# A change to a kernel

A Trainium2 kernel in Tile for eight cores. Each change is traced through the code before it is run; then its result is given, and at the end why.

## The inputs

From the reference program:

~~~python
D_MODEL = 1024
BATCH = 1
SEQ = 1024
DEPTH = 2
HEAD_DIM = 64
A_HEADS = 4
A_QK = 2 * HEAD_DIM
A_V = 2 * HEAD_DIM
A_WIDTH = A_HEADS * A_V
B_HEADS = 8
B_DIM = HEAD_DIM
B_WIDTH = B_HEADS * B_DIM
DILATED_BRANCHES = ((128, 1), (512, 4), (2048, 16))
ATTN_BLOCK = 128
EVEN_IN = 2 * A_HEADS * A_QK + A_WIDTH + 3 * B_WIDTH
C_HEADS = 4
C_DK = D_MODEL // 2 // C_HEADS
C_DV = D_MODEL // C_HEADS
C_GATE_RANK = 16
C_TAU = 16.0
C_CHUNK = 64
ODD_IN = 2 * C_HEADS * C_DK + 2 * C_HEADS * C_DV + C_GATE_RANK
FFN_HIDDEN = -(-8 * D_MODEL // (3 * 256)) * 256
N_EVEN = (DEPTH + 1) // 2
N_ODD = DEPTH // 2
EPS = 1e-6
kernel_name = "hybrid_diffattn_dilated_gla_block"
f32 = jnp.float32
_drawn_inputs = setup_float32
def setup_float32(seed: int = 0) -> dict:
    key = jax.random.key(0)
    ks = jax.random.split(key, 20)
    def w(k, shape, fan_in, gain=1.0):
        return jax.random.normal(k, shape, f32) * (gain * fan_in ** -0.5)
    return {
        "x": jax.random.normal(ks[0], (BATCH, SEQ, D_MODEL), f32),
        "c": jax.random.normal(ks[1], (BATCH, D_MODEL), f32),
        "ada_w": w(ks[2], (DEPTH, D_MODEL, 6 * D_MODEL), D_MODEL, 0.5),
        "ada_b": 0.01 * jax.random.normal(ks[3], (DEPTH, 6 * D_MODEL), f32),
        "norm_g": 1.0 + 0.02 * jax.random.normal(ks[4], (DEPTH, 4, D_MODEL), f32),
        "ev_w_in": w(ks[5], (N_EVEN, D_MODEL, EVEN_IN), D_MODEL),
        "ev_lambda": 0.1 * jax.random.normal(ks[6], (N_EVEN, 4, HEAD_DIM), f32),
        "ev_subln_g": 1.0 + 0.02 * jax.random.normal(ks[7], (N_EVEN, A_V), f32),
        "ev_w_out": w(ks[8], (N_EVEN, A_WIDTH + B_WIDTH, D_MODEL), A_WIDTH + B_WIDTH),
        "od_w_in": w(ks[9], (N_ODD, D_MODEL, ODD_IN), D_MODEL),
        "od_w_g2": w(ks[10], (N_ODD, C_GATE_RANK, C_HEADS * C_DK), C_GATE_RANK),
        "od_b_g2": 0.1 * jax.random.normal(ks[11], (N_ODD, C_HEADS * C_DK), f32),
        "od_head_g": 1.0 + 0.02 * jax.random.normal(ks[12], (N_ODD, C_DV), f32),
        "od_w_out": w(ks[13], (N_ODD, C_HEADS * C_DV, D_MODEL), C_HEADS * C_DV),
        "ffn_w_gate": w(ks[14], (DEPTH, D_MODEL, FFN_HIDDEN), D_MODEL),
        "ffn_w_up": w(ks[15], (DEPTH, D_MODEL, FFN_HIDDEN), D_MODEL),
        "ffn_w_down": w(ks[16], (DEPTH, FFN_HIDDEN, D_MODEL), FFN_HIDDEN),
    }
def setup_float32(seed=0):
    import zlib
    import numpy as np
    out = dict(_drawn_inputs(seed))
    spreads = {}
    factors = {}
    for name, (base, spread) in spreads.items():
        noise = np.random.default_rng([zlib.crc32(name.encode()), seed]).standard_normal(out[name].shape)
        drawn = base * np.exp(spread * noise) if base else spread * noise
        out[name] = __import__('jax').numpy.asarray(drawn.astype(out[name].dtype))
    for name, factor in factors.items():
        out[name] = (out[name] * factor).astype(out[name].dtype)
    return out
def setup_inputs():
    return {k: jnp.asarray(v).astype(jnp.bfloat16) for k, v in setup_float32(0).items()}
~~~

## The kernel

This version passes the check below. Parts that the changes do not touch are left out, as marked.

~~~python
import functools
import math
import numpy as np
from concourse import bass, mybir
from concourse.libnrt import (
    TRN2_NUM_CORES_PER_NODE,
    PhysicalAddress,
    get_dma_mask_from_physical,
    logical_to_physical_core_id,
)
from concourse.kernels.custom_comms.operand import DstId, remote_transfer
NODE = TRN2_NUM_CORES_PER_NODE
BF = mybir.dt.bfloat16
F32 = mybir.dt.float32
ACT = mybir.ActivationFunctionType
ALU = mybir.AluOpType
AX = mybir.AxisListType
GR = [list(range(8))]
EPS = 1e-6
D = 1024
# ... lines 21 to 26 stand in the diff
        "ffn_w_gate": (None, None, "hbm"),
        "ffn_w_up": (None, None, "hbm"),
        "ffn_w_down": (None, "hbm", None),
        "od_w_out": (None, "hbm", None),
        "od_w_g2": (None, None, "hbm"),
        "od_b_g2": (None, "hbm"),
# ... lines 33 to 36 left out
def arms(tc):
    n = NODE if phys_of(0) == phys_of(1) else 4 * NODE
    for arm in tc.SwitchCoreId([mybir.EngineType.Pool], n=n):
        ph = phys_of(arm.node_id_4 & 1)
        lg = arm.logical % NODE
        base = lg - lg % 8
        yield lg % 8, ph[lg], [ph[base + i] for i in range(8)]
def sends(sem, ps, items, per):
    taken = 0
    out = []
    for pd, dst, src in sorted(items, key=lambda it: bin(get_dma_mask_from_physical(ps, it[0])).count("1")):
        free = get_dma_mask_from_physical(ps, pd) & ~taken
        mine = [e for e in range(16) if free >> e & 1][:per]
        assert len(mine) == per
        m = sum(1 << e for e in mine)
        taken |= m
        pa = PhysicalAddress.from_phys(pd)
        out.append(remote_transfer(dst_ids=[DstId(rid=pa.rid, pnc=pa.pnc)], dma_engine_mask=m,
                                   remote_sem=sem, src=src, dst=dst))
    return out
def exchange(tc, shared, plan_of, total, per):
    with tc.collective(replica_groups=GR, shared_outs=shared, sems=1, alternate_barrier_sems=True) as cc:
        for r, ps, ph in arms(tc):
            items = [(ph[q], dst, src) for q, dst, src in plan_of(r)]
            cc.remote_dma_fused(sends(cc.sems[0].sem, ps, items, per))
        cc.wait_inc(cc.sems[0], total, acquire=shared)
def bcast(tc, dst, src, **kw):
    with tc.collective(replica_groups=GR, shared_outs=[dst], sems=1) as cc:
        inc = cc.remote_dma_broadcast_einops(dst, src, remote_sem=cc.sems[0], **kw)
        cc.wait_inc(cc.sems[0], inc, acquire=[dst])
def const_arrays():
    i = np.arange(128)[:, None]
    rel = np.arange(1024)[None, :] - 896
    d = i - rel
    n = ((d >= 0) & (d <= 128)).astype(np.float64) + ((d >= 0) & (d <= 512) & (d % 4 == 0)) + ((d >= 0) & (d % 16 == 0))
    mb = np.where(n > 0, np.log(np.maximum(n, 1)), NEG).astype(np.float32)
    core = np.zeros((8, 8), np.float32)
    for r in range(8):
        core[r, 0] = -(2.0 ** (-2.0 * (r // 2 + 1)))
# ... lines 76 to 81 stand in the diff
    same = (t // 64) == (c // 64)
    tl, cl = t % 64, c % 64
    u[:, 0] = np.where(same, (tl <= cl).astype(float) - (tl <= 31).astype(float), 0.0)
    u[:, 1] = np.where(c < 64, (t > c) & (t < 64), (t >= 64) & (t <= c))
    u[:, 2] = t <= c
    u[:, 3] = t > c
# ... lines 88 to 91 left out
def kernel(tc, ins, outs):
# ... lines 93 to 95 left out
    V, S, G, T = nc.vector, nc.scalar, nc.gpsimd, nc.tensor
# ... lines 97 to 103 left out
    par = pid % 2
    from contextlib import ExitStack
    with ExitStack() as es:
        pp = es.enter_context(tc.sbuf_pool(name="persist", bufs=1))
        ps = es.enter_context(tc.psum_pool(name="psum", bufs=1))
        def PA(name, dt=F32):
            return ps.tile([128, 1024], F32, name=name, tag="A", bufs=2)
        def PB(name, shape=(128, 512), dt=F32):
            return ps.tile(list(shape), dt, name=name, tag="B", bufs=4)
        def load(dst, src, eng=None):
            return (eng or nc.sync).dma_start(out=dst, in_=src)
        ident_f = pp.tile([128, 128], F32, name="ident_f")
        ident = pp.tile([128, 128], BF, name="ident")
# ... lines 117 to 123 stand in the diff
        wu0 = pp.tile([128, 8, HID], BF, name="wu", tag="wu")
        wd0 = pp.tile([128, MT, D], BF, name="wd", tag="wd")
        x_f = pp.tile([128, D], F32, name="x_f")
        x_b = pp.tile([128, D], BF, name="x_b")
        t_row = pp.tile([128, D], F32, name="t_row")
        A_row = [pp.tile([128, D], BF, name=f"A_row{i}") for i in range(2)]
        junk = pp.tile([128, D], BF, name="junk")
        diag = pp.tile([128, 128], BF, name="diag")
# ... lines 132 to 139 stand in the diff
            V.tensor_copy(dst[0:1], dep[0:1])
        def rstd2(ssq, name):
            b_ = pp.tile([128, 1], F32, name=name + "b", tag="rs_b", bufs=2)
            r = pp.tile([128, 1], F32, name=name, tag="rs_r", bufs=2)
            S.activation(b_[:], ssq[:, 1:2], ACT.Identity, scale=1.0 / D, bias=epst[:, 0:1])
            S.activation(r[:], ssq[:, 0:1], ACT.Ln, scale=1.0 / D, bias=b_[:, 0:1])
            S.activation(r[:], r[:], ACT.Exp, scale=-0.5)
# ... lines 147 to 160 left out
        def post_norm(yh, arow, name, stats=True):
            ssq = pp.tile([128, 2], F32, name=name + "ssq", tag="ssq2", bufs=2)
            hs = [slice(0, 512), slice(512, 1024)]
# ... lines 164 to 168 left out
            ssx = pp.tile([128, 2], F32, name=name + "ssx", tag="ssx", bufs=2)
            for h in range(2):
                V.scalar_tensor_tensor(x_b[:, hs[h]], t_row[:, hs[h]], r[:, 0:1], x_f[:, hs[h]], ALU.mult, ALU.add)
                if stats:
                    S.activation(junk[:, hs[h]], x_b[:, hs[h]], ACT.Square, accum_out=ssx[:, h:h + 1])
            state["r"] = r
            return ssx
# ... lines 176 to 194 stand in the diff
                acts.append(act)
                for m0 in range(0, MT, 4):
                    m1 = min(m0 + 4, MT)
                    w = (m1 - m0) * 128
                    pg = PB(f"pg{layer}{hi}{m0}")
                    pu = PB(f"pu{layer}{hi}{m0}")
                    for wt, pt in ((g, pg), (u, pu)):
                        for m in range(m0, m1):
                            for k in range(8):
                                T.matmul(pt[:, (m - m0) * 128:(m - m0 + 1) * 128], wt[:, k, m * 128:(m + 1) * 128], h[:, k, :], start=k == 0, stop=k == 7)
# ... lines 205 to 211 stand in the diff
                pd = []
                for n in range(2):
                    p = PB(f"pd{layer}{hi}{n}")
                    for m in range(MT):
                        T.matmul(p[:], acts[hi][:, m, :], d[:, m, n * 512:(n + 1) * 512], start=m == 0, stop=m == MT - 1 and hi == 1)
                    pd.append(p)
                    if hi:
                        (S.copy if n else V.tensor_copy)(dsend[:, n * 512:(n + 1) * 512], p[:])
                if hi:
                    exchange(tc, [drecv[:]], lambda r: [(r ^ 1, drecv[:], dsend[:])], 16, 16)
            for n in range(2):
                T.matmul(pd[n][:], ident[:], drecv[:, n * 512:(n + 1) * 512], start=False, stop=True)
            return post_norm(pd, arow, f"pf{layer}", not last)
        p1 = es.enter_context(ExitStack())
        q1 = p1.enter_context(tc.sbuf_pool(name="ph1", bufs=1))
# ... lines 227 to 247 left out
        for o, base, wd_ in ((0, 0 + pid * 64, 64), (64, 1536 + pid * 64, 64), (128, 512 + pid * 64, 64),
                             (192, 2048 + pid * 64, 64), (256, 1024 + hd2, 128), (385, 2560 + pid * 64, 64)):
            load(wq[:, :, o:o + wd_], win[:, :, bass.ds(base, wd_)])
        TB = q1.tile([128, 1024], F32, name="TB")
        TA = q1.tile([128, 1024], F32, name="TA")
        load(TB[:], mb_d[:, :])
        lamr = q1.tile([128, 4, 64], BF, name="lamr")
# ... lines 255 to 261 left out
        lp = q1.tile([128, 2, 64], F32, name="lp")
        ls = q1.tile([128, 2], F32, name="ls")
        nlam = q1.tile([128, 1], F32, name="nlam")
# ... lines 265 to 269 left out
        G.affine_select(out=TA[:], in_=TA[:], pattern=[[-1, 1024]], compare_op=ALU.is_ge, fill=NEG, base=896, channel_multiplier=1)
# ... lines 271 to 316 left out
        shb = q1.tile([128, 8], BF, name="shb")
# ... lines 318 to 334 left out
        qT = q1.tile([128, 1024], BF, name="qT")
        kT = q1.tile([128, 1024], BF, name="kT")
        vs = q1.tile([128, 8, 193], BF, name="vs")
        for n in range(2):
# ... lines 339 to 343 left out
            for t in range(4 * n, 4 * n + 4, 2):
                p = PB(f"vp{t}", (128, 2, 193))
                for i in range(2):
                    for k in range(8):
                        T.matmul(p[:, i, :], h1T[:, k, (t + i) * 128:(t + i + 1) * 128], wqs[:, k, 256:449], start=k == 0, stop=k == 7)
                V.tensor_tensor(vs[:, t:t + 2, :], p[:], vb[:].unsqueeze(1).to_broadcast([128, 2, 193]), ALU.add)
        V.tensor_copy(x_f[:], x_b[:])
        V.tensor_copy(U4[:], U4f[:])
        wo0 = q1.tile([128, 8, D], BF, name="wo0")
# ... lines 353 to 391 stand in the diff
        def make_row(l, which, dst):
# ... lines 393 to 425 stand in the diff
        G.tensor_copy(yb[:, 4:8, :].rearrange("p a (b c) -> p (a b) c", b=2), o_recv[:, :, 128:192])
        V.scalar_tensor_tensor(ya[:], o_recv[:, 1::2, 0:128], nlam[:, 0:1], o_recv[:, 0::2, 0:128], ALU.mult, ALU.add)
        for h in range(4):
            S.activation(junk[:, 0:128], ya[:, h, :], ACT.Square, accum_out=s4[:, h:h + 1])
        S.activation(s4[:], s4[:], ACT.Ln, scale=1.0 / 128, bias=epst[:, 0:1])
        S.activation(s4[:], s4[:], ACT.Exp, scale=-0.5)
# ... lines 432 to 441 left out
        py = [PB(f"py{n}") for n in range(2)]
# ... lines 443 to 445 left out
        ssx = post_norm(py, A_row[0], "pa0")
        x_update()
        p1.close()
        q2 = es.enter_context(tc.sbuf_pool(name="ph2", bufs=1, reuse_waits="tile"))
        od = q2.tile([128, 8, 1552], BF, name="od")
        wo1 = q2.tile([128, 4, D], BF, name="wo1")
# ... lines 452 to 639 stand in the diff
~~~

## The check

Each version is built for the chip and then run in the instruction-level simulator with its race detector on. The run must end, and the outputs must be finite and agree with the reference within bounds. A version can fail by a data race, a semaphore race, a deadlock, NaN or inf, wrong values, a read of memory that it has not written, or a refusal by the build. The simulator fills memory that was never written with NaN and refuses most reads of bytes that still belong to an earlier tile. Tile gives a tile its slot at its first write; tiles of one tag take their slots in the order in which the code first writes them, while other ready work may be reordered; a deadlock over slots is found when the kernel is built.

## Change 1, to the kernel above

~~~diff
--- before.py
+++ after.py
@@ -21,6 +21,8 @@
 HID = 1408
 MT = HID // 128
 NEG = -1.0e30
+EXP_SET = "natural_log_exp_and_others"
+SILU_SET = "silu_and_others"
 LAM_INIT = 0.8 - 0.6 * math.exp(0.0)
 def input_shard_spec():
     return {
@@ -76,6 +78,8 @@
         core[r, 1] = -(2.0 ** (-1.0 * (r + 1)))
         for q in range(3):
             core[r, 2 + q] = 1.0 if q < r // 2 else 0.0
+        core[r, 5] = r % 2
+        core[r, 6] = 1 - r % 2
     t = np.arange(128)[:, None]
     c = np.arange(128)[None, :]
     u = np.zeros((128, 4, 128), np.float32)
@@ -117,7 +121,6 @@
         tri = pp.tile([128, 128], F32, name="tri")
         U4 = pp.tile([128, 512], BF, name="U4")
         core = pp.tile([128, 8], F32, name="core")
-        mhalf = pp.tile([128, 16], F32, name="mhalf")
         cols = pp.tile([128, 72], F32, name="cols")
         mods = pp.tile([128, 2, 48], F32, name="mods")
         wg0 = pp.tile([128, 8, HID], BF, name="wg", tag="wg")
@@ -132,8 +135,9 @@
         hT_own = pp.tile([128, 8, 128], BF, name="hT_own")
         one1 = pp.tile([1, 1], BF, name="one1")
         epst = pp.tile([128, 1], F32, name="epst")
-        S.preload_act_table_set("natural_log_exp_and_others")
-        V.memset(mhalf[:], -0.5)
+        def preload(which):
+            tc.keep_in_program_order(S.preload_act_table_set(which))
+        preload(EXP_SET)
         V.memset(epst[:], EPS)
         V.memset(one1[:], 1.0)
         def gate(dst, dep):
@@ -176,19 +180,24 @@
         def x_update():
             V.scalar_tensor_tensor(x_f[:], t_row[:], state["r"][:, 0:1], x_f[:], ALU.mult, ALU.add)
         def row_bcast(dst, colv, name):
-            p = PA(name)
             cb = pp.tile([128, 8], BF, name=name + "cb", tag="cb", bufs=2)
             V.tensor_copy(cb[:], colv)
-            for c in range(8):
-                T.matmul(p[:, c * 128:(c + 1) * 128], cb[:, c:c + 1].to_broadcast([128, 128]), ident[:], start=True, stop=True)
-            S.copy(dst, p[:])
-        def ffn(layer, g, u, d, arow, sp, ssx, last):
+            for hf in range(2):
+                p = PB(f"{name}{hf}", (128, 4, 128))
+                for c in range(4):
+                    T.matmul(p[:, c, :], cb[:, hf * 4 + c:hf * 4 + c + 1].to_broadcast([128, 128]), ident[:], start=True, stop=True)
+                S.copy(dst[:, hf * 512:(hf + 1) * 512], p[:].rearrange("p c t -> p (c t)"))
+        def ffn(layer, g, u, d, arow, sp, ssx, last, after=None):
             gcol = sp.tile([128, 8], F32, name=f"gcol{layer}")
             h_par = sp.tile([128, 8, 128], BF, name=f"hpar{layer}")
             V.scalar_tensor_tensor(gcol[:], mods[:, layer, 32:40], 1.0, cols[:, layer * 32 + 16:layer * 32 + 24], ALU.add, ALU.mult)
             norm_T(ssx, gcol, mods[:, layer, 24:32], lambda c: hT_own[:, c, :], f"f{layer}")
-            S.preload_act_table_set("silu_and_others")
+            preload(SILU_SET)
+            if layer:
+                x_update()
             exchange(tc, [h_par[:]], lambda r: [(r ^ 1, h_par[:], hT_own[:])], 16, 16)
+            if after:
+                after(h_par)
             acts = []
             for hi, h in enumerate((hT_own, h_par)):
                 act = sp.tile([128, MT, 128], BF, name=f"act{layer}{hi}")
@@ -205,7 +214,7 @@
                     sg = sp.tile([128, 512], F32, name=f"sg{layer}{hi}{m0}", tag="sg", bufs=2)
                     S.activation(sg[:, :w], pg[:, :w], ACT.Silu)
                     V.tensor_tensor(act[:, m0:m1, :].rearrange("p m t -> p (m t)"), sg[:, :w], pu[:, :w], ALU.mult)
-            S.preload_act_table_set("natural_log_exp_and_others")
+            preload(EXP_SET)
             dsend = sp.tile([128, D], BF, name=f"dsend{layer}")
             drecv = sp.tile([128, D], BF, name=f"drecv{layer}")
             for hi in (1, 0):
@@ -353,39 +362,56 @@
         ada_r = q1.tile([128, 8, 1280], BF, name="ada_r", tag="xb")
         load(ada_r[:, :, 0:512], ins["ada_w"][0].rearrange("(p j) n -> p j n", j=8)[:, :, bass.ds(2048 + pid * 512, 512)])
         load(ada_r[:, :, 512:1280], ins["ada_w"][1].rearrange("(p j) n -> p j n", j=8)[:, :, bass.ds(pid * 768, 768)])
+        gate(wo0[:, 0, 0:1], shb[:, 0:1])
         load(wo0[:], ins["ev_w_out"][0].rearrange("(c p) n -> p c n", p=128))
         for a in range(0, 8, 2):
+            gate(wg0[:, a, 0:1], shb[:, 0:1])
             load(wg0[:, a:a + 2], ins["ffn_w_gate"][0, a * 128:(a + 2) * 128].rearrange("(c p) n -> p c n", p=128))
         for a in range(0, 8, 2):
+            gate(wu0[:, a, 0:1], shb[:, 0:1])
             load(wu0[:, a:a + 2], ins["ffn_w_up"][0, a * 128:(a + 2) * 128].rearrange("(c p) n -> p c n", p=128))
         o_send = q1.tile([128, 8, 192], BF, name="o_send")
         o_recv = q1.tile([128, 8, 192], BF, name="o_recv")
-        def attend(qb):
+        items = [(qb, hd) for qb in range(7, -1, -1) for hd in range(2)]
+        heads = ((0, TA, 0, 128, 128, 0), (64, TB, 128, 64, 0, 128))
+        live = {}
+        def att_scores(i):
+            qb, hd = items[i]
+            hb, tab = heads[hd][:2]
             nk = (qb + 1) * 128
-            for hb, tab, vo, vw, dc, oo in ((0, TA, 0, 128, 128, 0), (64, TB, 128, 64, 0, 128)):
-                sp_ = PA(f"s{qb}{hb}")
-                for n0 in range(0, nk, 512):
-                    n1 = min(n0 + 512, nk)
-                    T.matmul(sp_[:, n0:n1], qT[hb:hb + 64, qb * 128:(qb + 1) * 128], kT[hb:hb + 64, n0:n1], start=True, stop=True)
-                sn = q1.tile([128, 1024], F32, name=f"sn{qb}{hb}", tag="sn", bufs=3)
-                nm = q1.tile([128, 1], F32, name=f"nm{qb}{hb}", tag="nm", bufs=4)
-                V.tensor_tensor_reduce(sn[:, :nk], sp_[:, :nk], tab[:, 896 - qb * 128:1024], -1.0, 3.0e38, ALU.add, ALU.min, nm[:])
-                pr_ = q1.tile([128, 1024], BF, name=f"p{qb}{hb}", tag="p", bufs=3)
-                S.activation(pr_[:, :nk], sn[:, :nk], ACT.Exp, bias=nm[:], scale=-1.0)
-                ptp = PB(f"ptp{qb}{hb}", (128, 8, 128), BF)
-                for b in range(qb + 1):
-                    T.transpose(ptp[:, b, :], pr_[:, b * 128:(b + 1) * 128], ident[:])
-                pt = q1.tile([128, 8, 128], BF, name=f"pt{qb}{hb}", tag="pt", bufs=3)
-                if hb and qb % 2:
-                    V.tensor_copy(pt[:, :qb + 1, :], ptp[:, :qb + 1, :])
-                else:
-                    S.copy(pt[:, :qb + 1, :], ptp[:, :qb + 1, :])
-                po = PB(f"po{qb}{hb}", (128, 130))
-                for b in range(qb + 1):
-                    T.matmul(po[:, 0:vw + 1], pt[:, b, :], vs[:, b, vo:vo + vw + 1], start=b == 0, stop=b == qb)
-                rc = q1.tile([128, 1], F32, name=f"rc{qb}{hb}", tag="rc", bufs=4)
-                V.reciprocal(rc[:], po[:, dc:dc + 1])
-                V.tensor_scalar(o_send[:, qb, oo:oo + vw], po[:, 1 - (dc > 0):1 - (dc > 0) + vw], rc[:, 0:1], None, ALU.mult)
+            sp_ = PA(f"s{qb}{hb}")
+            for n0 in range(0, nk, 512):
+                n1 = min(n0 + 512, nk)
+                T.matmul(sp_[:, n0:n1], qT[hb:hb + 64, qb * 128:(qb + 1) * 128], kT[hb:hb + 64, n0:n1], start=True, stop=True)
+            sn = q1.tile([128, 1024], F32, name=f"sn{qb}{hb}", tag="sn", bufs=3)
+            nm = q1.tile([128, 1], F32, name=f"nm{qb}{hb}", tag="nm", bufs=4)
+            V.tensor_tensor_reduce(sn[:, :nk], sp_[:, :nk], tab[:, 896 - qb * 128:1024], -1.0, 3.0e38, ALU.add, ALU.min, nm[:])
+            pr_ = q1.tile([128, 1024], BF, name=f"p{qb}{hb}", tag="p", bufs=3)
+            S.activation(pr_[:, :nk], sn[:, :nk], ACT.Exp, bias=nm[:], scale=-1.0)
+            live[i] = pr_
+        def att_flip(i):
+            qb, hd = items[i]
+            pr_ = live[i]
+            ptp = PB(f"ptp{qb}{hd}", (128, 8, 128), BF)
+            for b in range(qb + 1):
+                T.transpose(ptp[:, b, :], pr_[:, b * 128:(b + 1) * 128], ident[:])
+            pt = q1.tile([128, 8, 128], BF, name=f"pt{qb}{hd}", tag="pt", bufs=3)
+            if hd and qb % 2:
+                V.tensor_copy(pt[:, :qb + 1, :], ptp[:, :qb + 1, :])
+            else:
+                S.copy(pt[:, :qb + 1, :], ptp[:, :qb + 1, :])
+            live[i] = pt
+        def att_out(i):
+            qb, hd = items[i]
+            pt = live.pop(i)
+            _, _, vo, vw, dc, oo = heads[hd]
+            po = PB(f"po{qb}{hd}", (128, 130))
+            for b in range(qb + 1):
+                T.matmul(po[:, 0:vw + 1], pt[:, b, :], vs[:, b, vo:vo + vw + 1], start=b == 0, stop=b == qb)
+            rc = q1.tile([128, 1], F32, name=f"rc{qb}{hd}", tag="rc", bufs=4)
+            V.reciprocal(rc[:], po[:, dc:dc + 1])
+            v0 = 0 if dc else 1
+            V.tensor_scalar(o_send[:, qb, oo:oo + vw], po[:, v0:v0 + vw], rc[:, 0:1], None, ALU.mult)
         rowL1 = [pp.tile([128, D], BF, name=f"rowL1{i}") for i in range(2)]
         gtmp = q1.tile([128, 8], F32, name="gtmp")
         sub_c = pp.tile([128, 1], F32, name="sub_c")
@@ -393,33 +419,41 @@
             V.scalar_tensor_tensor(gtmp[:], mods[:, l, 16 + 24 * which:24 + 24 * which], 1.0,
                                    cols[:, l * 32 + 8 + 16 * which:l * 32 + 16 + 16 * which], ALU.add, ALU.mult)
             row_bcast(dst[:], gtmp[:], f"rb{l}{which}")
-        for qb in (7, 6, 5, 4):
-            attend(qb)
         pm1 = PB("pm1")
         mod_cols(pm1, 0, ada_r, 256, 10)
         ms1 = q1.tile([128, 10], F32, name="ms1")
         mr1 = q1.tile([128, 8, 10], F32, name="mr1")
         V.tensor_copy(ms1[:], pm1[:, 0:10])
         bcast(tc, mr1[:], ms1[:], repeat="R p f -> S p R f")
-        attend(3)
-        V.tensor_tensor(lp[:], lamr[:, 0::2, :], lamr[:, 1::2, :], ALU.mult)
-        V.reduce_sum(ls[:], lp[:], AX.X)
-        S.activation(ls[:], ls[:], ACT.Exp)
-        V.tensor_tensor(nlam[:], ls[:, 1:2], ls[:, 0:1], ALU.subtract)
-        V.tensor_scalar(nlam[:], nlam[:], -LAM_INIT, None, ALU.add)
-        V.tensor_scalar(sub_c[:], cols[:, 64:65], 1.0 - LAM_INIT, None, ALU.mult)
-        for qb in (2, 1, 0):
-            attend(qb)
+        def between(s_):
+            if s_ == 9:
+                V.tensor_copy(mods[:, 0, 16:48].rearrange("p (r f) -> p r f", r=8), mr1[:, :, 0:4])
+                V.tensor_copy(mods[:, 1, :].rearrange("p (r f) -> p r f", r=8), mr1[:, :, 4:10])
+                V.tensor_tensor(lp[:], lamr[:, 0::2, :], lamr[:, 1::2, :], ALU.mult)
+                V.reduce_sum(ls[:], lp[:], AX.X)
+                S.activation(ls[:], ls[:], ACT.Exp)
+                V.tensor_tensor(nlam[:], ls[:, 1:2], ls[:, 0:1], ALU.subtract)
+                V.tensor_scalar(nlam[:], nlam[:], -LAM_INIT, None, ALU.add)
+                V.tensor_scalar(sub_c[:], cols[:, 64:65], 1.0 - LAM_INIT, None, ALU.mult)
+            if 10 <= s_ < 14:
+                n_ = s_ - 10
+                make_row(n_ // 2, n_ % 2, (A_row + rowL1)[n_])
+        with tc.manual_schedule(engines={mybir.EngineType.PE}):
+            N_ = len(items)
+            att_scores(0)
+            att_scores(1)
+            att_flip(0)
+            for s_ in range(N_):
+                if s_ + 2 < N_:
+                    att_scores(s_ + 2)
+                if s_ + 1 < N_:
+                    att_flip(s_ + 1)
+                att_out(s_)
+                between(s_)
         bcast(tc, o_recv[:], o_send[:], rearrange="R p S f -> S p R f")
         for a, b in ((0, 4), (4, 8), (8, 11)):
             gate(wd0[:, a, 0:1], o_recv[:, 0, 0:1])
             load(wd0[:, a:b], ins["ffn_w_down"][0, a * 128:b * 128].rearrange("(c p) n -> p c n", p=128))
-        V.tensor_copy(mods[:, 0, 16:48].rearrange("p (r f) -> p r f", r=8), mr1[:, :, 0:4])
-        V.tensor_copy(mods[:, 1, :].rearrange("p (r f) -> p r f", r=8), mr1[:, :, 4:10])
-        make_row(0, 0, A_row[0])
-        make_row(0, 1, A_row[1])
-        make_row(1, 0, rowL1[0])
-        make_row(1, 1, rowL1[1])
         ya = q1.tile([128, 4, 128], F32, name="ya", tag="sn", bufs=3)
         s4 = q1.tile([128, 4], F32, name="s4")
         yb = q1.tile([128, 8, 128], BF, name="yb", tag="p", bufs=3)
@@ -452,188 +486,216 @@
         wg1 = q2.tile([128, 8, HID], BF, name="wg1")
         wg2b = q2.tile([17, 256], BF, name="wg2b")
         odw = ins["od_w_in"][0].rearrange("(c p) n -> p c n", p=128)
-        for o, base, w_ in ((1536, 3072, 16), (0, par * 256, 256), (256, 512 + par * 256, 256), (512, 1024 + par * 512, 512), (1024, 2048 + par * 512, 512)):
-            load(od[:, :, o:o + w_], odw[:, :, 3072:3088] if o == 1536 else odw[:, :, bass.ds(base, w_)])
-        load(wg2b[0:16, :], ins["od_w_g2"][0])
-        load(wg2b[16:17, :], ins["od_b_g2"][:, :])
-        load(wo1[:], ins["od_w_out"][0].rearrange("(c p) n -> p c n", p=128))
-        for a in range(0, 8, 4):
-            load(wg1[:, a:a + 4], ins["ffn_w_gate"][1, a * 128:(a + 4) * 128].rearrange("(c p) n -> p c n", p=128))
+        def load_ph2(h_par):
+            dep = h_par[:, 0, 0:1]
+            for o, base, w_ in ((1536, 3072, 16), (256, 512 + par * 256, 256), (0, par * 256, 256), (512, 1024 + par * 512, 512), (1024, 2048 + par * 512, 512)):
+                gate(od[:, 0, o:o + 1], dep)
+                load(od[:, :, o:o + w_], odw[:, :, 3072:3088] if o == 1536 else odw[:, :, bass.ds(base, w_)])
+            load(wg2b[0:16, :], ins["od_w_g2"][0])
+            load(wg2b[16:17, :], ins["od_b_g2"][:, :])
+            gate(wo1[:, 0, 0:1], dep)
+            load(wo1[:], ins["od_w_out"][0].rearrange("(c p) n -> p c n", p=128))
+            for a in range(0, 8, 2):
+                gate(wg1[:, a, 0:1], dep)
+                load(wg1[:, a:a + 2], ins["ffn_w_gate"][1, a * 128:(a + 2) * 128].rearrange("(c p) n -> p c n", p=128))
         with tc.sbuf_pool(name="f0", bufs=1) as sp0:
-            ssx = ffn(0, wg0, wu0, wd0, A_row[1], sp0, ssx, False)
+            ssx = ffn(0, wg0, wu0, wd0, A_row[1], sp0, ssx, False, load_ph2)
         wu1 = pp.tile([128, 8, HID], BF, name="wu1", tag="wu")
         wd1 = pp.tile([128, MT, D], BF, name="wd1", tag="wd")
         with tc.sbuf_pool(name="gla", bufs=1) as g:
             gcol = g.tile([128, 8], F32, name="gcolo")
             V.scalar_tensor_tensor(gcol[:], mods[:, 1, 8:16], 1.0, cols[:, 32:40], ALU.add, ALU.mult)
             norm_T(ssx, gcol, mods[:, 1, 0:8], lambda c: hT_own[:, c, :], "o1")
-            x_update()
-            h3 = g.tile([128, 2, 8, 128], BF, name="h3", tag="h3")
-            exchange(tc, [h3[:]], lambda r: [(r, h3[:, r % 2], hT_own[:]), (r ^ 1, h3[:, r % 2], hT_own[:])], 16, 8)
-            for a in range(0, 8, 2):
-                gate(wu1[:, a, 0:1], h3[:, 0, 0, 0:1])
-                load(wu1[:, a:a + 2], ins["ffn_w_up"][1, a * 128:(a + 2) * 128].rearrange("(c p) n -> p c n", p=128))
-            glT = g.tile([32, 256], BF, name="glT")
+            h_par = g.tile([128, 8, 128], BF, name="hpo")
+            exchange(tc, [h_par[:]], lambda r: [(r ^ 1, h_par[:], hT_own[:])], 16, 16)
+            hs = (hT_own, h_par)
+            glT = g.tile([32, 2, 128], BF, name="glT")
             V.memset(glT[:], 1.0)
-            pg = PB("pgl")
-            for k in range(8):
-                T.matmul(pg[0:16, 0:256], od[:, k, 1536:1552], h3[:, :, k, :], start=k == 0, stop=k == 7)
-            V.tensor_copy(glT[0:16, :], pg[0:16, 0:256])
+            pgl = PB("pgl", (128, 2, 128))
             pz = PB("pz", (128, 2, 256))
-            for b in range(2):
-                T.matmul(pz[:, b, :], glT[0:17, b * 128:(b + 1) * 128], wg2b[:], start=True, stop=True)
-            az = g.tile([128, 512], F32, name="az", tag="az")
-            la = g.tile([128, 512], F32, name="la", tag="la")
-            lah = g.tile([128, 2, 256], BF, name="lah")
-            lal = g.tile([128, 2, 256], BF, name="lal")
-            pzf = pz[:].rearrange("p b n -> p (b n)")
-            S.activation(az[:], pzf, ACT.Abs)
-            S.activation(az[:], az[:], ACT.Exp, scale=-1.0)
-            S.activation(az[:], az[:], ACT.Ln, bias=1.0)
-            V.scalar_tensor_tensor(la[:], pzf, 0.0, az[:], ALU.min, ALU.subtract)
-            V.tensor_copy(lah[:].rearrange("p b n -> p (b n)"), la[:])
-            V.tensor_tensor(lal[:].rearrange("p b n -> p (b n)"), la[:], lah[:].rearrange("p b n -> p (b n)"), ALU.subtract)
-            qk = []
-            for nm_, o, sc in (("q", 0, 128.0 ** -0.5), ("k", 256, 1.0)):
-                t_ = g.tile([128, 4, 128], BF, name=f"g{nm_}T")
-                p = PB(f"p{nm_}", (128, 4, 128))
+            az = g.tile([128, 2, 256], F32, name="az")
+            la = g.tile([128, 2, 256], BF, name="la")
+            gq = g.tile([128, 2, 2, 128], BF, name="gq")
+            gk = g.tile([128, 2, 2, 128], BF, name="gk")
+            gv = g.tile([128, 2, 512], BF, name="gv")
+            sr = g.tile([128, 2, 512], F32, name="sr")
+            pqk = {}
+            def gates(s_):
+                for k in range(8):
+                    T.matmul(pgl[0:16, s_, :], od[:, k, 1536:1552], hs[s_][:, k, :], start=k == 0, stop=k == 7)
+                V.tensor_copy(glT[0:16, s_, :], pgl[0:16, s_, :])
+                T.matmul(pz[:, s_, :], glT[0:17, s_, :], wg2b[:], start=True, stop=True)
+                S.activation(az[:, s_, :], pz[:, s_, :], ACT.Abs)
+                S.activation(az[:, s_, :], az[:, s_, :], ACT.Exp, scale=-1.0)
+                S.activation(az[:, s_, :], az[:, s_, :], ACT.Ln, bias=1.0)
+                V.scalar_tensor_tensor(la[:, s_, :], pz[:, s_, :], 0.0, az[:, s_, :], ALU.min, ALU.subtract)
+            def proj_qk(nm_, s_, o, dst, sc):
+                p = PB(f"p{nm_}{s_}", (128, 2, 128))
                 for h in range(2):
                     for k in range(8):
-                        T.matmul(p[:, 2 * h:2 * h + 2, :], od[:, k, o + h * 128:o + (h + 1) * 128], h3[:, :, k, :], start=k == 0, stop=k == 7)
-                S.activation(t_[:], p[:], ACT.Copy, scale=sc)
-                qk.append(t_)
-            gq, gk = qk
-            E = g.tile([128, 5, 4, 128], BF, name="E")
-            Dk = g.tile([128, 4], F32, name="Dk")
+                        T.matmul(p[:, h, :], od[:, k, o + h * 128:o + (h + 1) * 128], hs[s_][:, k, :], start=k == 0, stop=k == 7)
+                V.tensor_scalar(dst[:, :, s_, :], p[:], sc, None, ALU.mult)
+            def proj_v(s_):
+                p = PB(f"pv{s_}")
+                for k in range(8):
+                    T.matmul(p[:], hs[s_][:, k, :], od[:, k, 512:1024], start=k == 0, stop=k == 7)
+                V.tensor_copy(gv[:, s_, :], p[:])
+            def proj_r(s_):
+                p = PB(f"prr{s_}")
+                for k in range(8):
+                    T.matmul(p[:], hs[s_][:, k, :], od[:, k, 1024:1536], start=k == 0, stop=k == 7)
+                S.activation(sr[:, s_, :], p[:], ACT.Silu)
+            gates(0)
+            proj_qk("k", 0, 256, gk, 1.0)
+            proj_v(0)
+            gates(1)
+            proj_qk("k", 1, 256, gk, 1.0)
+            proj_v(1)
+            x_update()
+            for a in range(0, 8, 2):
+                gate(wu1[:, a, 0:1], h_par[:, 0, 0:1])
+                load(wu1[:, a:a + 2], ins["ffn_w_up"][1, a * 128:(a + 2) * 128].rearrange("(c p) n -> p c n", p=128))
+            E = g.tile([128, 2, 2, 5, 128], BF, name="E")
+            Dk = g.tile([128, 2, 2], F32, name="Dk")
+            cD = g.tile([128, 2, 2], F32, name="cD")
+            aD = g.tile([128, 2, 2], F32, name="aD")
+            D1 = g.tile([128, 2, 2], F32, name="D1")
+            kE = g.tile([128, 2, 2, 128], BF, name="kE")
+            kn = g.tile([128, 2, 2, 128], BF, name="kn")
+            LS = g.tile([128, 514], BF, name="LS")
+            LR = g.tile([128, 4, 514], BF, name="LR")
+            G.memset(LR[:], 0.0)
+            pb = []
             for h in range(2):
-                for b in range(2):
-                    i = 2 * h + b
-                    p = PB(f"pb{i}", (128, 4, 128))
-                    T.matmul(p[:], lah[:, b, h * 128:(h + 1) * 128], U4[:], start=True, stop=False)
-                    T.matmul(p[:], lal[:, b, h * 128:(h + 1) * 128], U4[:], start=False, stop=True)
-                    S.activation(E[:, 0:4, i, :], p[:], ACT.Exp)
-                    S.activation(E[:, 4, i, :], p[:, 0, :], ACT.Exp, scale=-1.0)
-                    S.activation(Dk[:, i:i + 1], p[:, 2, 127:128], ACT.Exp)
-            gv = g.tile([128, 2, 512], BF, name="gv")
-            for b in range(2):
-                p = PB(f"pv{b}")
-                for k in range(8):
-                    T.matmul(p[:], h3[:, b, k, :], od[:, k, 512:1024], start=k == 0, stop=k == 7)
-                V.tensor_copy(gv[:, b, :], p[:])
-            kE = g.tile([128, 4, 128], BF, name="kE", tag="kE")
-            qB = g.tile([128, 4, 128], BF, name="qB")
-            qt = g.tile([128, 4, 128], BF, name="qt")
-            kt = g.tile([128, 4, 128], BF, name="kt")
-            ko = g.tile([128, 4, 64], BF, name="ko")
-            qo = g.tile([128, 4, 64], BF, name="qo")
-            V.tensor_tensor(kE[:], gk[:], E[:, 3], ALU.mult)
-            V.tensor_tensor(qt[:], gq[:], E[:, 0], ALU.mult)
-            V.tensor_tensor(kt[:], gk[:], E[:, 4], ALU.mult)
-            V.tensor_tensor(ko[:], gk[:, :, 0:64], E[:, 1, :, 0:64], ALU.mult)
-            V.tensor_tensor(qo[:], gq[:, :, 64:128], E[:, 1, :, 64:128], ALU.mult)
-            V.tensor_tensor(qB[:], gq[:], E[:, 2], ALU.mult)
+                p = ps.tile([128, 2, 4, 128], F32, name=f"pb{h}", tag="A", bufs=2)
+                pb.append(p)
+                for s_ in range(2):
+                    T.matmul(p[:, s_], la[:, s_, h * 128:(h + 1) * 128], U4[:], start=True, stop=True)
+                S.activation(E[:, h, :, 3, :], p[:, :, 3, :], ACT.Exp)
+                S.activation(Dk[:, h, :], p[:, :, 2, 127], ACT.Exp)
+            pL = PB("pL", (128, 2, 256))
             pk = PB("pkn", (128, 4, 128), BF)
-            for i in range(4):
-                T.transpose(pk[:, i, :], kE[:, i, :], ident[:])
-            kn = g.tile([128, 4, 128], BF, name="kn", tag="kE")
-            V.tensor_copy(kn[:], pk[:])
-            LS = g.tile([128, 520], BF, name="LS")
-            LR = g.tile([128, 4, 520], BF, name="LR")
-            V.memset(LR[:], 0.0)
-            V.memset(LS[:], 0.0)
-            L0 = g.tile([128, 2, 256], F32, name="L0")
+            V.tensor_scalar(D1[:], Dk[:], -1.0, None, ALU.add)
+            for s_ in range(2):
+                V.tensor_scalar(cD[:, :, s_], D1[:, :, 1 - s_], core[:, 6 - s_:7 - s_], 1.0, ALU.mult, ALU.add)
+                V.tensor_scalar(aD[:, :, s_], D1[:, :, 1 - s_], core[:, 5 + s_:6 + s_], 1.0, ALU.mult, ALU.add)
+            V.tensor_tensor(LS[:, 512:514], Dk[:, :, 0], Dk[:, :, 1], ALU.mult)
             for h in range(2):
-                p = PB(f"pL{h}", (128, 2, 256))
-                for b in range(2):
-                    T.matmul(p[:, b, :], kn[:, 2 * h + b, :], gv[:, b, h * 256:(h + 1) * 256], start=True, stop=True)
-                S.copy(L0[:, h, :], p[:, 0, :])
-                V.scalar_tensor_tensor(LS[:, h * 256:(h + 1) * 256], L0[:, h, :], Dk[:, 2 * h + 1:2 * h + 2], p[:, 1, :], ALU.mult, ALU.add)
-            Dt = g.tile([128, 2], F32, name="Dt")
-            V.tensor_tensor(Dt[:], Dk[:, 0::2], Dk[:, 1::2], ALU.mult)
-            V.tensor_copy(LS[:, 512:514], Dt[:])
-            V.tensor_tensor(LS[:, 514:516], Dt[:], LS[:, 512:514], ALU.subtract)
+                for s_ in range(2):
+                    V.scalar_tensor_tensor(kE[:, h, s_, :], gk[:, h, s_, :], cD[:, h, s_:s_ + 1], E[:, h, s_, 3, :], ALU.mult, ALU.mult)
+                    T.transpose(pk[:, 2 * h + s_, :], kE[:, h, s_, :], ident[:])
+            V.tensor_copy(kn[:].rearrange("p h s t -> p (h s) t"), pk[:])
+            for h in range(2):
+                for s_ in range(2):
+                    T.matmul(pL[:, h, :], kn[:, h, s_, :], gv[:, s_, h * 256:(h + 1) * 256], start=s_ == 0, stop=s_ == 1)
+            S.copy(LS[:, 0:512], pL[:].rearrange("p h v -> p (h v)"))
             def state_plan(r):
                 return [(q, LR[:, r // 2], LS[:]) for q in range(8) if q % 2 == r % 2 and q != r]
             exchange(tc, [LR[:]], state_plan, 12, 4)
+            proj_qk("q", 0, 0, gq, 128.0 ** -0.5)
+            proj_qk("q", 1, 0, gq, 128.0 ** -0.5)
+            for h in range(2):
+                S.activation(E[:, h, :, 0:3, :], pb[h][:, :, 0:3, :], ACT.Exp)
+                S.activation(E[:, h, :, 4, :], pb[h][:, :, 0, :], ACT.Exp, scale=-1.0)
+            preload(SILU_SET)
+            proj_r(1)
+            proj_r(0)
+            preload(EXP_SET)
             for a, b in ((0, 3), (3, 6), (6, 9), (9, 11)):
                 gate(wd1[:, a, 0:1], LR[:, 0, 0:1])
                 load(wd1[:, a:b], ins["ffn_w_down"][1, a * 128:b * 128].rearrange("(c p) n -> p c n", p=128))
-            sr = g.tile([128, 2, 512], F32, name="sr", tag="sr")
-            for b in range(2):
-                p = PB(f"prr{b}")
-                for k in range(8):
-                    T.matmul(p[:], h3[:, b, k, :], od[:, k, 1024:1536], start=k == 0, stop=k == 7)
-                if b == 0:
-                    S.preload_act_table_set("silu_and_others")
-                S.activation(sr[:, b, :], p[:], ACT.Silu)
-            S.preload_act_table_set("natural_log_exp_and_others")
-            at = g.tile([128, 4, 128], BF, name="at")
-            V.memset(at[:], 0.0)
-            for i in range(4):
-                p = PB(f"pat{i}", (128, 128))
-                T.matmul(p[0:64, 0:64], kt[:, i, 0:64], qt[:, i, 0:64], start=True, stop=True)
-                T.matmul(p[0:64, 64:128], ko[:, i, :], qo[:, i, :], start=True, stop=True)
-                T.matmul(p[64:128, 64:128], kt[:, i, 64:128], qt[:, i, 64:128], start=True, stop=True)
-                V.tensor_tensor(at[0:64, i, :], p[0:64, :], tri[0:64, :], ALU.mult)
-                V.tensor_tensor(at[64:128, i, 64:128], p[64:128, 64:128], tri[64:128, 64:128], ALU.mult)
-            Si = g.tile([128, 2, 2, 256], BF, name="Si")
-            Sf = g.tile([128, 2, 256], F32, name="Sf", tag="az")
-            wq_ = g.tile([128, 3, 2], F32, name="wcoef")
-            dd = g.tile([128, 2], F32, name="dd")
-            V.memset(dd[:], 1.0)
-            for q in (2, 1, 0):
-                V.tensor_scalar(wq_[:, q, :], dd[:], core[:, 2 + q:3 + q], None, ALU.mult)
-                if q:
-                    e = g.tile([128, 2], F32, name=f"e{q}")
-                    V.tensor_tensor(e[:], LR[:, q, 512:514], LR[:, q, 514:516], ALU.add)
-                    V.tensor_scalar(e[:], e[:], -1.0, core[:, 2 + q:3 + q], ALU.add, ALU.mult)
-                    V.scalar_tensor_tensor(dd[:], e[:], 1.0, dd[:], ALU.add, ALU.mult)
-            for h in range(2):
-                V.tensor_scalar(Sf[:, h, :], LR[:, 0, h * 256:(h + 1) * 256], wq_[:, 0, h:h + 1], None, ALU.mult)
-                V.scalar_tensor_tensor(Sf[:, h, :], LR[:, 1, h * 256:(h + 1) * 256], wq_[:, 1, h:h + 1], Sf[:, h, :], ALU.mult, ALU.add)
-                V.scalar_tensor_tensor(Sf[:, h, :], LR[:, 2, h * 256:(h + 1) * 256], wq_[:, 2, h:h + 1], Sf[:, h, :], ALU.mult, ALU.add)
-                S.copy(Si[:, 0, h, :], Sf[:, h, :])
-                V.scalar_tensor_tensor(Si[:, 1, h, :], Sf[:, h, :], Dk[:, 2 * h:2 * h + 1], L0[:, h, :], ALU.mult, ALU.add)
+            qB = g.tile([128, 2, 2, 128], BF, name="qB")
+            qt = g.tile([128, 2, 2, 128], BF, name="qt")
+            kt = g.tile([128, 2, 2, 128], BF, name="kt")
+            kU = g.tile([128, 2, 2, 128], BF, name="kU")
+            ko = g.tile([128, 2, 2, 64], BF, name="ko")
+            qo = g.tile([128, 2, 2, 64], BF, name="qo")
+            V.tensor_tensor(qt[:], gq[:], E[:, :, :, 0, :], ALU.mult)
+            V.tensor_tensor(kt[:], gk[:], E[:, :, :, 4, :], ALU.mult)
+            G.tensor_tensor(ko[:], gk[:, :, :, 0:64], E[:, :, :, 1, 0:64], ALU.mult)
+            G.tensor_tensor(qo[:], gq[:, :, :, 64:128], E[:, :, :, 1, 64:128], ALU.mult)
+            V.tensor_tensor(qB[:], gq[:], E[:, :, :, 2, :], ALU.mult)
+            V.tensor_tensor(kU[:], gk[:], E[:, :, :, 3, :], ALU.mult)
+            at = g.tile([128, 2, 2, 128], BF, name="at")
+            ax = g.tile([128, 2, 2, 128], BF, name="ax")
+            G.memset(at[:], 0.0)
+            pat = PB("pat", (128, 2, 2, 128))
+            pax = PB("pax", (128, 2, 2, 128))
+            for s_ in (1, 0):
+                for h in range(2):
+                    T.matmul(pat[0:64, s_, h, 0:64], kt[:, h, s_, 0:64], qt[:, h, s_, 0:64], start=True, stop=True)
+                    T.matmul(pat[0:64, s_, h, 64:128], ko[:, h, s_, :], qo[:, h, s_, :], start=True, stop=True)
+                    T.matmul(pat[64:128, s_, h, 64:128], kt[:, h, s_, 64:128], qt[:, h, s_, 64:128], start=True, stop=True)
+                    T.matmul(pax[:, s_, h, :], kU[:, h, 1 - s_, :], qB[:, h, s_, :], start=True, stop=True)
+            V.tensor_tensor(at[0:64].rearrange("p s h t -> p (s h) t"), pat[0:64].rearrange("p s h t -> p (s h) t"),
+                            tri[0:64, :].unsqueeze(1).to_broadcast([64, 4, 128]), ALU.mult)
+            V.tensor_tensor(at[64:128, :, :, 64:128].rearrange("p s h t -> p (s h) t"), pat[64:128, :, :, 64:128].rearrange("p s h t -> p (s h) t"),
+                            tri[64:128, 64:128].unsqueeze(1).to_broadcast([64, 4, 64]), ALU.mult)
+            for s_ in range(2):
+                V.tensor_scalar(ax[:, s_], pax[:, s_], core[:, 5 + s_:6 + s_], None, ALU.mult)
+            po = PA("po")
+            for s_ in (1, 0):
+                for h in range(2):
+                    o_ = po[:, s_ * 512 + h * 256:s_ * 512 + (h + 1) * 256]
+                    T.matmul(o_, at[:, s_, h, :], gv[:, s_, h * 256:(h + 1) * 256], start=h == 0, stop=False)
+                    T.matmul(o_, ax[:, s_, h, :], gv[:, 1 - s_, h * 256:(h + 1) * 256], start=False, stop=False)
+            am = g.tile([128, 3, 2, 2], F32, name="am")
+            fD = g.tile([128, 2, 2], F32, name="fD")
+            for q in range(3):
+                V.tensor_scalar(am[:, q], aD[:], core[:, 2 + q:3 + q], None, ALU.mult)
+            V.scalar_tensor_tensor(fD[:], LR[:, 1:3, 512:514], -1.0, core[:, 3:5].unsqueeze(2).to_broadcast([128, 2, 2]), ALU.add, ALU.mult)
+            V.scalar_tensor_tensor(am[:, 0:2], fD[:, 1].unsqueeze(1).unsqueeze(3).to_broadcast([128, 2, 2, 2]), 1.0, am[:, 0:2], ALU.add, ALU.mult)
+            V.scalar_tensor_tensor(am[:, 0], fD[:, 0].unsqueeze(2).to_broadcast([128, 2, 2]), 1.0, am[:, 0], ALU.add, ALU.mult)
+            ss = g.tile([128, 2, 2], F32, name="ss")
+            ro = g.tile([128, 2, 2], F32, name="ro")
             go = g.tile([128, 2, 512], BF, name="go")
-            ss = g.tile([128, 4], F32, name="ss")
-            pos = []
-            for b in range(2):
-                p = PB(f"po_{b}", (128, 2, 256))
+            gT = g.tile([128, 2, 4, 128], BF, name="gT")
+            dsend = g.tile([128, D], BF, name="dsendo")
+            drecv = g.tile([128, D], BF, name="drecvo")
+            yo = []
+            for s_ in (1, 0):
+                for q in (2, 1, 0):
+                    for h in range(2):
+                        qc = g.tile([128, 128], BF, name=f"qc{s_}{q}{h}", tag="qc", bufs=6)
+                        V.tensor_scalar(qc[:], qB[:, h, s_, :], am[:, q, h, s_:s_ + 1], None, ALU.mult)
+                        T.matmul(po[:, s_ * 512 + h * 256:s_ * 512 + (h + 1) * 256], qc[:], LR[:, q, h * 256:(h + 1) * 256], start=False, stop=q == 0 and h == 1)
                 for h in range(2):
-                    T.matmul(p[:, h, :], at[:, 2 * h + b, :], gv[:, b, h * 256:(h + 1) * 256], start=True, stop=False)
-                    T.matmul(p[:, h, :], qB[:, 2 * h + b, :], Si[:, b, h, :], start=False, stop=True)
-                    S.activation(junk[:, 0:256], p[:, h, :], ACT.Square, accum_out=ss[:, 2 * b + h:2 * b + h + 1])
-                pos.append(p)
-            ro = g.tile([128, 4], F32, name="ro")
-            S.activation(ro[:], ss[:], ACT.Ln, scale=1.0 / 256, bias=epst[:, 0:1])
-            S.activation(ro[:], ro[:], ACT.Exp, scale=-0.5)
-            gT = g.tile([128, 8, 128], BF, name="gT", tag="la")
-            pgt = PB("pgt", (128, 8, 128), BF)
-            for b in range(2):
+                    S.activation(junk[:, 0:256], po[:, s_ * 512 + h * 256:s_ * 512 + (h + 1) * 256], ACT.Square, accum_out=ss[:, s_, h:h + 1])
+                S.activation(ro[:, s_, :], ss[:, s_, :], ACT.Ln, scale=1.0 / 256, bias=epst[:, 0:1])
+                S.activation(ro[:, s_, :], ro[:, s_, :], ACT.Exp, scale=-0.5)
                 for h in range(2):
-                    V.scalar_tensor_tensor(go[:, b, h * 256:(h + 1) * 256], pos[b][:, h, :], ro[:, 2 * b + h:2 * b + h + 1], sr[:, b, h * 256:(h + 1) * 256], ALU.mult, ALU.mult)
+                    V.scalar_tensor_tensor(go[:, s_, h * 256:(h + 1) * 256], po[:, s_ * 512 + h * 256:s_ * 512 + (h + 1) * 256], ro[:, s_, h:h + 1],
+                                           sr[:, s_, h * 256:(h + 1) * 256], ALU.mult, ALU.mult)
+                pgt = PB(f"pgt{s_}", (128, 4, 128), BF)
                 for f in range(4):
-                    T.transpose(pgt[:, b * 4 + f, :], go[:, b, f * 128:(f + 1) * 128], ident[:])
-            V.tensor_scalar(gT[:, 0::2, :], pgt[:, 0::2, :], cols[:, 65:66], None, ALU.mult)
-            S.activation(gT[:, 1::2, :], pgt[:, 1::2, :], ACT.Copy, scale=cols[:, 66:67])
-            part = g.tile([128, 2, D], BF, name="part", tag="h3")
-            rs = g.tile([128, 2, D], BF, name="rs")
-            for b in range(2):
+                    T.transpose(pgt[:, f, :], go[:, s_, f * 128:(f + 1) * 128], ident[:])
+                V.tensor_scalar(gT[:, s_, 0::2, :], pgt[:, 0::2, :], cols[:, 65:66], None, ALU.mult)
+                S.activation(gT[:, s_, 1::2, :], pgt[:, 1::2, :], ACT.Copy, scale=cols[:, 66:67])
                 for n in range(2):
-                    p = PB(f"pyo{b}{n}")
+                    p = PB(f"pyo{s_}{n}")
                     for f in range(4):
-                        T.matmul(p[:], gT[:, b * 4 + f, :], wo1[:, f, n * 512:(n + 1) * 512], start=f == 0, stop=f == 3)
-                    (S.copy if n else V.tensor_copy)(part[:, b, n * 512:(n + 1) * 512], p[:])
-            exchange(tc, [rs[:]], lambda r: [(r, rs[:, r % 2], part[:, r % 2]), (r ^ 1, rs[:, r % 2], part[:, 1 - r % 2])], 16, 8)
-            yo = [PB(f"yo{n}") for n in range(2)]
+                        T.matmul(p[:], gT[:, s_, f, :], wo1[:, f, n * 512:(n + 1) * 512], start=f == 0, stop=f == 3 and s_ == 1)
+                    if s_:
+                        (S.copy if n else V.tensor_copy)(dsend[:, n * 512:(n + 1) * 512], p[:])
+                    else:
+                        yo.append(p)
+                if s_:
+                    exchange(tc, [drecv[:]], lambda r: [(r ^ 1, drecv[:], dsend[:])], 16, 16)
             for n in range(2):
-                for i in range(2):
-                    T.matmul(yo[n][:], ident[:], rs[:, i, n * 512:(n + 1) * 512], start=i == 0, stop=i == 1)
+                T.matmul(yo[n][:], ident[:], drecv[:, n * 512:(n + 1) * 512], start=False, stop=True)
             ssx = post_norm(yo, rowL1[0], "pa1")
-            x_update()
         with tc.sbuf_pool(name="f1", bufs=1) as sp1:
+            every = sp1.tile([128, 7, D], BF, name="every")
+            G.memset(every[:], 0.0)
             ffn(1, wg1, wu1, wd1, rowL1[1], sp1, ssx, True)
-            every = sp1.tile([128, 8, D], BF, name="every")
-            bcast(tc, every[:], x_b[:], repeat="R p f -> S p R f")
-            for t in range(0, 8, 2):
-                load(out[0].rearrange("(r p) f -> p r f", p=128)[:, t:t + 2], every[:, t:t + 2])
+            oview = out[0].rearrange("(r p) f -> p r f", p=128)
+            load(oview[:, 0], x_b[:])
+            with tc.collective(replica_groups=GR, shared_outs=[every[:]], sems=1, alternate_barrier_sems=True) as cc:
+                for r, ps_, ph in arms(tc):
+                    if r:
+                        cc.remote_dma_fused(sends(cc.sems[0].sem, ps_, [(ph[0], every[:, r - 1], x_b[:])], 8))
+                    else:
+                        cc.wait_entry_barrier(synchronizes=[every[:]])
+                        cc.wait_inc(cc.sems[0], 56, acquire=[every[:]])
+            for a, b in ((0, 2), (2, 4), (4, 6), (6, 7)):
+                load(oview[:, a + 1:b + 1], every[:, a:b])
~~~

### Trace

1. Hunks, in order.
 - Set names are added.
 - `core` columns 5 and 6 are filled.
 - `mhalf` goes.
 - `preload` wraps table loads with `tc.keep_in_program_order`.
 - `row_bcast` moves from one tag A tile to two tag B tiles.
 - `ffn` gains `after` and an inner `x_update` for layer 1.
 - Weight loads gain `gate` copies.
 - Attention splits into scores, flip and out under `manual_schedule` for PE, with `between`.
 - Phase 2 loads move into `load_ph2`.
 - GLA is rewritten: `h_par`, `pgl`, `pz`, `pb` (tag A), `pL`, `pk`, 514-wide `LS`/`LR`, `pat`, `pax`, `po` (tag A), `qc`, pair exchange of `dsend`/`drecv`.
 - The final broadcast becomes a gather into `every` on core 0, count 56.

2. `mhalf`: no printed line reads it, and `rstd2` uses `ACT.Exp, scale=-0.5`. Some helper lines are left out, so nothing more is claimed.

3. Attention slots. Tag A holds two tiles of 1024 fp32 (two banks each) and tag B four banks, 8 in all. Does fixed PE order cycle? Scores 0 and 1 take both A slots; flip 0 takes a B slot; trip s=0 issues scores 2, which needs `sn` of item 0 to have been reduced. That reduce needs scores 0, the table `TA`, a `sn` slot (3) and a `nm` slot (4). Then flip 1, then out 0, whose `pt` was copied from `ptp` 0. Middle trip s=10: scores 12, flip 11, out 10, then two `row_bcast` B tiles, each freed by its `S.copy`. Last trip s=15: only out 15. At most two or three `p` and `pt` tiles are live against 3. Every release hangs on earlier instructions, so no cycle appears.

4. `between(9)` reads `mr1`, whose broadcast and `pm1` matmuls stand before the manual block. `make_row` runs at s=10..13 with `(A_row + rowL1)[n_]`: (0,0), (0,1), (1,0), (1,1), the same pairing as the removed calls. `row_bcast` writes halves 0:512 and 512:1024. All four rows are complete before `post_norm` uses one.

5. `att_out`: item 0 has dc=128, so v0=0, columns 0:128. Item 1 has dc=0, so v0=1, columns 1:65. These equal the former expression.

6. `x_update` moves. After "pa0" it is still called; in GLA it follows `proj_v(1)`; after "pa1" it now runs inside `ffn(1)` by `if layer:`. Each precedes the next `post_norm` that overwrites `t_row`. Three updates before, three now. The `rs_r` slot freed by it is needed only at that later `post_norm`, so no slot cycle.

7. Gates: `V.tensor_copy(dst[0:1], dep[0:1])` writes one element that the following load overwrites, a tracked write-after-write. `load_ph2` runs after the exchange of `h_par`, which waits on no later V work. `od`, `wg2b` and `wo1` are all loaded there before the GLA reads them, and `wg1` before `ffn(1)` reads it. `wu1` and `wd1` take slots freed by layer 0's ffn.

8. Table order: Abs/Exp/Ln of `gates` and both sets of `E` stand before `preload(SILU_SET)`; `proj_r(1)` and `proj_r(0)` follow; `preload(EXP_SET)` precedes the Ln/Exp for `ro`. The Trainium skill (ScalarE: Activation LUTs) warns that a function missing from the active set silently gives wrong results, which a compiler pass that puts in the loads normally prevents; the program order here is right.

9. B slots in GLA: `pgl`, `pz`, pk0, pv0 fill four. `gates(1)` writes the existing `pgl` and `pz`; pk1 takes a freed slot after the V copy of pk0. Then `pv1`, `pk`, `pL`, two q, two r, `pat`, `pax`, then `pgt1`, two `pyo`, `pgt0`, two `yo`. Never more than four need be live. Tag A: `pb0`, `pb1`, then `po` after `pb[0]`'s last exponential. No deadlock.

10. `po` accumulation, the boldest part. For s=1, columns 512:1024 are one bank. h=0 issues `start=h==0`, clearing the whole bank's bits. h=1's first matmul has start=False. Does it add stale data? The Trainium skill (PSUM) states that a matmul without `first_mm` overwrites where the bit is clear, and recommends `first_mm` only on the first group in a bank with disjoint columns. Could h=1 go first? Both write the same bank of `po`, where Tile gives two TensorE instructions queue order, and h=0 is first in code. Later additions share their region with the first write and stay ordered. The h=0 region never gets stop=True of its own, but the last matmul in its bank, h=1 at q=0, has it, and the Square reads follow all writes.

11. `pat`, `pax`: every matmul is start and stop, nothing accumulates. `pat[64:128, ..., 0:64]` is unwritten, but the V read takes only 64:128 there, and `at` was zeroed. `pL`: h=0 finishes before h=1's start clears bits.

12. Algebra by parity. For par=0 own is the first block: `cD[0]` uses core[6]=1, own keys times the partner's D; `aD[1]` uses core[6]=1, partner queries times own D; `ax[0]` uses core[5]=0, `ax[1]` core[6]=1. For par=1 the roles swap. Correct. `pax` is `kU.T @ qB`, laid out keys by queries, right as lhsT with `gv[:, 1-s_]`.

13. State weights: `am[:, q] = aD * [q < r//2]`; q=0 and 1 are multiplied by 1+fD of q=2, q=0 also by that of q=1. For r//2=1, core[3:5]=0 so fD=0, factors 1. For r//2=3 they give D2 and D1·D2. `LR` rows never received are zero from `G.memset`, so no NaN. Broadcast shapes [128,2,2,2] and [128,2,2] agree. `LS` 0:512 and 512:514 are all written; 3 senders × 4 = 12.

14. Precision: `la` loses its low half and D goes to bf16. Log decays are summed in fp32 PSUM with about 2^-9 relative rounding per term; decays change by small fractions of a percent. Not enough for a bf16 network.

15. Operands: `G.tensor_tensor` touches only SBUF. V instructions take at most one PSUM tensor. `tri[64:128]` and `pat[64:128]` start in the same quadrant. `cD` mixes a pointer and an immediate, as the removed `e` line did.

16. Space: old gla tiles come to about 44 KiB per partition, new ones about 42; `every` shrinks by 2 KiB. No growth.

17. Final gather: seven senders × 8 = 56, matching `wait_inc(..., 56)`. Core 0 waits the entry barrier with `synchronizes=[every[:]]` after the memset and acquires `every`. Core r fills `every[:, r-1]`, output at block r; core 0's block comes from `x_b`. Cores other than 0 write zeros, finite thanks to the memset. Is only core 0's output compared? The output's spec is not printed. `sends` also asserts 8 free engines towards core 0; the mask function is not printed. Both stay residual risks.

18. Weighing: no certain fault was traced. The riskiest new access is the gather with a wait in one arm, closed by `cc.wait_inc(cc.sems[0], 56, acquire=[every[:]])`; next is the `po` bank, closed by `start=h==0`. The forecast is a pass, with doubt on the output of the other cores and the engine mask.

Verdict before the run: it passes the check (chance of passing: 70 in 100).

### Result

The version was refused by the build.

~~~text
AssertionError: scalar_tensor_tensor: in0 lowers to [[4, 128], [0, 2], [1, 2], [0, 2]], which has 3 free dimensions of more than one element; the compiler back end takes at most two besides the partition dimension (contiguous dimensions merge: slice or rearrange the operand so that they do, or issue one scalar_tensor_tensor per outer index) (the compiler back end: "ScalarTensorTensor instruction requires 2D or 3D inputs")
~~~

## Trying a fix

The message refuses a `scalar_tensor_tensor` whose `in0` has three free dimensions of more than one element, where two are allowed. The operand is `fD[:, 1].unsqueeze(1).unsqueeze(3).to_broadcast([128, 2, 2, 2])`. `fD` holds 4 elements per partition, hence `[4, 128]`; the copies over `q` give `[0, 2]`, the heads `[1, 2]`, the copies over blocks `[0, 2]`. The zero steps on both sides of the head step keep these from merging. Change 1 added the line. A repair must apply the same factor to `am[:, 0]` and `am[:, 1]` with at most two free dimensions: one instruction per `q`, the form of the line after it. The other printed `scalar_tensor_tensor` operands have one or two free dimensions, so only this line needs mending.

~~~diff
--- before.py
+++ after.py
@@ -645,5 +645,6 @@
                 V.tensor_scalar(am[:, q], aD[:], core[:, 2 + q:3 + q], None, ALU.mult)
             V.scalar_tensor_tensor(fD[:], LR[:, 1:3, 512:514], -1.0, core[:, 3:5].unsqueeze(2).to_broadcast([128, 2, 2]), ALU.add, ALU.mult)
-            V.scalar_tensor_tensor(am[:, 0:2], fD[:, 1].unsqueeze(1).unsqueeze(3).to_broadcast([128, 2, 2, 2]), 1.0, am[:, 0:2], ALU.add, ALU.mult)
+            for q in range(2):
+                V.scalar_tensor_tensor(am[:, q], fD[:, 1].unsqueeze(2).to_broadcast([128, 2, 2]), 1.0, am[:, q], ALU.add, ALU.mult)
             V.scalar_tensor_tensor(am[:, 0], fD[:, 0].unsqueeze(2).to_broadcast([128, 2, 2]), 1.0, am[:, 0], ALU.add, ALU.mult)
             ss = g.tile([128, 2, 2], F32, name="ss")
~~~

Each `in0` now lowers to the partition dimension, heads with step 1 and blocks with step 0, which is within the limit, and `am[:, q]` has four contiguous elements. The values are those intended, and no tile or count changes. What remains is what the refusal hid: the shared bank of `po`, the interleaved groups in `pL`, slot order, and the final gather with its wait in one arm. These keep the chance well below certainty. Chance of passing: 62 in 100.

The patched version passed the check.

The run confirms that two free dimensions per operand are accepted and that nothing else in change 1 fails this check; the patched version was not run on a chip. The patch cures the fault for the check: it gives up only the folding of two products into one instruction. The forecast's "interleaved groups in `pL`" is wrong: under `for h in range(2):` the matmuls with `start=s_ == 0, stop=s_ == 1` finish one head's group before the next begins.

## Why change 1 failed

The rule comes from the build's message: a `scalar_tensor_tensor` operand may keep at most two free dimensions of more than one element once contiguous ones have merged. Before the change nothing was broadcast here. The weight was built one `q` at a time, by `V.scalar_tensor_tensor(dd[:], e[:], 1.0, dd[:], ALU.add, ALU.mult)` on `[128, 2]` tiles, with one free dimension each.

On a chip. The build refuses this version, so no program exists and nothing reaches a chip.

The trace in hindsight. Step 13 reached the line and closed it with "Broadcast shapes [128,2,2,2] and [128,2,2] agree". Equal shapes were taken for a legal operand; the steps and the number of dimensions left after merging were never written out. Step 15, the operand check, looked at PSUM inputs, quadrants and pointer scalars, and did not count dimensions either.

The `fD` line beside it stays within two: in0 is `[514, 2], [1, 2]` and in1 is `[1, 2], [0, 2]`.

Step 18 speaks of the gather "with a wait in one arm". `cc.wait_inc` only declares the count; the later loads from `every`, named in `acquire=`, are what wait.

The counts hold on recount: 12 and 56 increments, and about 44.7 against 42.2 KiB for the GLA pool. Step 17's "Cores other than 0 write zeros" holds only for blocks 1 to 7: `load(oview[:, 0], x_b[:])` stands outside the arms, so every core writes its own `x_b` to block 0. The lines that step 17 doubted stand unchanged in the patched version, which passed, so neither doubt was a fault under this check.

To carry over. When a change gives a `scalar_tensor_tensor` a new operand shape, by a broadcast or by a slice, write out each operand's steps, merge the contiguous ones and check that at most two free dimensions of more than one element remain. A zero step on both sides of a real one leaves three.
